# A change to a kernel

A Trainium2 kernel in raw Bass. Each change is traced through the code before it is run; then its result is given, and at the end why.

## The inputs

From the reference program:

~~~python
D_MODEL = 1024
BATCH = 1
SEQ = 256
DEPTH = 2
GRID_W = 64
CTX_LEN = 256
N_MIXERS = 2
N_HYENA = (DEPTH + N_MIXERS - 1) // N_MIXERS
N_MLSTM = DEPTH // N_MIXERS
N_SUB = 3
N_MOD = 3 * N_SUB
D_FF = 2816
NORM_EPS = 1e-6
POS_BASE = 10000.0
HY_ORDER = 2
HY_SHORT = 3
HY_EMB = 33
HY_BANDS = (HY_EMB - 1) // 2
HY_FILT_HIDDEN = 64
HY_DECAY_SLOW = -math.log(1e-2) / 1.5
HY_DECAY_FAST = -math.log(1e-2) / 0.3
ML_INNER = 2 * D_MODEL
ML_HEADS = 4
ML_HEAD_DIM = ML_INNER // ML_HEADS
ML_QKV_BLOCK = 4
ML_CONV = 3
ML_CHUNK = 64
ML_NORM_EPS = 1e-5
ML_FGATE_BIAS_LO = 3.0
ML_FGATE_BIAS_HI = 6.0
kernel_name = 'hyena_mlstm_macaron_dit'
~~~

The reference program's inputs, by name, type and shape:

~~~text
x: float32 [1, 256, 1024]
c: float32 [1, 1024]
ctx: float32 [1, 256, 1024]
c_ctx: float32 [1024]
ada_w: float32 [2, 1024, 9216]
ada_b: float32 [2, 9216]
norm_g: float32 [2, 3, 1024]
final_g: float32 [1024]
ffn_w_in: float32 [2, 2, 1024, 5632]
ffn_w_out: float32 [2, 2, 2816, 1024]
hy_w_in: float32 [1, 1024, 3072]
hy_b_in: float32 [1, 3072]
hy_conv_w: float32 [1, 3, 3072]
hy_conv_b: float32 [1, 3072]
hy_f_w1: float32 [1, 33, 64]
hy_f_b1: float32 [1, 64]
hy_f_w2: float32 [1, 64, 64]
hy_f_b2: float32 [1, 64]
hy_f_w3: float32 [1, 64, 4096]
hy_f_b3: float32 [1, 4096]
hy_f_freq: float32 [1, 2, 64]
hy_log_decay: float32 [1, 2, 2, 1024]
hy_skip: float32 [1, 2, 1024]
hy_w_out: float32 [1, 1024, 1024]
hy_b_out: float32 [1, 1024]
ml_w_up: float32 [1, 1024, 4096]
ml_conv_w: float32 [1, 3, 2048]
ml_conv_b: float32 [1, 2048]
ml_w_q: float32 [1, 512, 4, 4]
ml_w_k: float32 [1, 512, 4, 4]
ml_w_v: float32 [1, 512, 4, 4]
ml_w_gate: float32 [1, 6144, 16]
ml_b_gate: float32 [1, 16]
ml_norm_g: float32 [1, 2048]
ml_skip: float32 [1, 2048]
ml_w_down: float32 [1, 2048, 1024]
~~~

## The kernel

This version passes the check below. Parts that the changes do not touch are left out, as marked.

~~~python
import math
from contextlib import ExitStack
import numpy as np
import concourse.bass as bass
from concourse import mybir
F32 = mybir.dt.float32
F32R = mybir.dt.float32r
ALU = mybir.AluOpType
ACT = mybir.ActivationFunctionType
P = 128
D = 1024
KT = D // P
# ... lines 13 to 39 left out
def column_places():
    at, n = {}, 0
    for name, k in (("norm_g", 48), ("final_g", 8), ("hy_b_in", 24), ("hy_conv_w", 72), ("hy_conv_b", 24),
                    ("hy_skip", 16), ("hy_b_out", 8), ("ml_conv_w", 48), ("ml_conv_b", 16), ("ml_norm_g", 16),
                    ("ml_skip", 16), ("ada_b", 144), ("cond", 16), ("f_freq", 2), ("f_b1", 1), ("f_b2", 1),
                    ("b_gate", 4), ("mean_w", 1), ("eps_norm", 1), ("eps_ml", 1), ("eps_filt", 1),
# ... lines 46 to 49 left out
def build(nc, dram):
    at, n_vec = column_places()
    with ExitStack() as ctx:
# ... lines 53 to 58 left out
        def over(name, shape, offset, dt=F32):
            return nc.alloc_sbuf_tensor_at(name, shape, dt, offset=offset)
# ... lines 61 to 73 left out
        scr_at = place[0]
# ... lines 75 to 80 left out
        mods = fixed("mods", [P, 144, 2])
        mod_cols = mods[:].rearrange("p a b -> p (a b)")
        coef_a = fixed("coef_a", [P, NSUB, KT, 2])
        coef_g = fixed("coef_g", [P, NSUB, KT, 2])
        ident = fixed("ident", [P, P])
        ones = fixed("ones", [P, P])
        cols4 = fixed("cols4", [P, 2, 4])
        cond_pad = fixed("cond_pad", [P, KT, 32])
        rnorm = fixed("rnorm", [P, 2, KT])
        assert place[0] <= nc.sbuf_usable_end, place[0] - nc.sbuf_usable_end
        def col(name, i=0, n=1):
            return vec[:, at[name] + i:at[name] + i + n]
        hidden = scratch
        silu_g = over("silu_g", [P, 2, TOK], tmp_at)
        ada_part = over("ada_part", [P, 512], tmp_at + 4096)
        cond_bc = over("cond_bc", [P, 2, D], ada_at)
        ada_w = over("ada_w", [P, 2, D], ada_at + 8192)
        ada_prod = over("ada_prod", [P, D], scr_at + FT * TOK * 4)
        nrm = scr_at + 32768
        tn = over("tn", [P, 4, TOK], nrm)
        sq = over("sq", [P, 2, TOK], nrm + 8192)
        diag = over("diag", [P, 4, P], nrm + 12288)
        sq_sum = over("sq_sum", [P, TOK], nrm + 14336)
        w3aug = over("w3aug", [P, 2, 2, 512], scr_at)
        edecay = over("edecay", [P, 2, 2, 512], scr_at + 8192)
        fsd = over("fsd", [P, 2, 2, 512], scr_at + 16384)
        dft_f = over("dft_f", [P, 2, 2, P], scr_at + 24576)
        pos = over("pos", [P, KT, LAT], scr_at + 32768)
        window = over("window", [P, 2, 2, 512], w_lo_at + 4 * BLK)
        fmlp = over("fmlp", [P, 4, 256], act_at)
# ... lines 111 to 117 stand in the diff
                  over("ada_in3", [P, 4, 512], kst_at + 16384)[:], over("ada_in4", [P, 4, 512], kst_at + 24576)[:]]
        kst = over("kst", [P, 2, 4, D], kst_at)
        hyp = scratch
        pad = over("pad", [P, 2, 2, 258], tmp_at)
        dft_h = over("dft_h", [P, 2, 2, P], ada_at + 8192)
        dft_i = over("dft_i", [P, 2, 2, 256], ada_at + 10240)
        zt = over("zt", [P, 2, 2, 512], act_at)
        zf = over("zf", [P, 2, 4, 512], act_at + 8192)
        pwa = over("pwa", [P, 2, 512], tmp_at)
        gb = over("gb", [P, KT, 2], tmp_at + 6144)
        pwb = over("pwb", [P, 2, 512], tmp_at + 4096)
        wg4 = over("wg4", [P, 3, IT, 4, 16], kst_at)
        w4 = over("w4", [P, 3, IT, 4], kst_at + 24576)
        v_tok = over("v_tok", [P, 4, INNER], kst_at)
        score = over("score", [P, HEADS, 2, TOK], scr_at)
        xs = over("xs", [P, IT, LAT], scr_at + 16384)
        xc_head = over("xc_head", [P, HT, TOK], scr_at + 32768)
        q_head = over("q_head", [P, HT, LAT], scr_at + 40960)
        xc = over("xc", [P, 2, TOK], scr_at + 45056)
        bd = over("bd", [P, 2, HT, 3, P], ada_at)
        zs = over("zs", [P, IT, LAT], scr_at + 32768)
        row_i = over("row_i", [P, 2, TOK], tmp_at)
        row_f = over("row_f", [P, 2, TOK], tmp_at + 4096)
        row_c = over("row_c", [P, 2, TOK], ada_at)
        row_d = over("row_d", [P, 2, TOK], ada_at + 4096)
        row_e = over("row_e", [P, 2, TOK], ada_at + 8192)
        row_g = over("row_g", [P, 2, TOK], ada_at + 12288)
        gsum = over("gsum", [P, TOK], ada_at + 12288)
        mask = over("mask", [P, 2, P], ada_at + 14336)
        pd = [over("pd0", [P, 2, TOK], tmp_at), over("pd1", [P, 2, TOK], ada_at + 4096)]
# ... lines 148 to 151 left out
        ym = over("ym", [P, IT, LAT], scr_at)
        out_sb = over("out_sb", [P, KT, LAT], scr_at)
        ps = ctx.enter_context(nc.psum_tensor("ps", [P, 8, 512], F32))
# ... lines 155 to 162 left out
        ada_used, ada_evac, ada_cols, ada_mods = sem("ada_used"), sem("ada_evac"), sem("ada_cols"), sem("ada_mods")
# ... lines 164 to 176 left out
        f_pe, f_act, f_dve = sem("filter_pe"), sem("filter_act"), sem("filter_dve")
# ... lines 178 to 194 left out
        hn_norm = sem("hn_norm")
        hn_std, hn_ready, hnt_done, ym_step, ym_ready = (
            sem("hn_std"), sem("hn_ready"), sem("hnt_done"), sem("ym_step"), sem("ym_ready"))
        out_ready = sem("out_ready")
        IN_BEFORE = [0, 11, 15, 26, 37, 45]
        OUT_BLOCKS = [G_FFN[0] + 22, G_HYOUT, G_FFN[1] + 22, G_FFN[2] + 22, G_MLDN, G_FFN[3] + 22]
        OUT_N = [NFO, 4, NFO, NFO, 8, NFO]
        NORM_BLOCKS = [0] + [g + n for g, n in zip(OUT_BLOCKS, OUT_N)]
        def ss_col(n, t, w):
            return ps[:, t:t + w, 0] if n else ps[:, 0, t:t + w]
        def spectrum_banks(u, part):
            return ((6, 7), (4, 0) if u == 3 else (2, 3))[part]
        def spreads(n):
            return n + max(0, min(n, 5) - 2)
        def rb_bank(n):
            return 6 if n else 4
        def turn_bank(st):
            return 4 if st == 1 else 6
        def inv_bank(st):
            return 0 if st == 7 else 4
        SKIP_BANKS = (5, 7, 4, 6)
        ROW = {s: i + 1 for i, s in enumerate(
            ("zero", "gsum0", "gsum1", "i0", "f0", "i1", "f1", "abs", "lf", "cum0", "cum1", "cum2", "cum3", "g",
             "max0", "max1", "max2", "max3", "m"))}
        PE_F = {s: i + 1 for i, s in enumerate(
            ["mlp0", "mlp1", "taps0_0", "taps0_1",
             "taps1_0", "im0", "re0", "taps1_1", "sums0",
             "taps2_0", "im1", "re1", "taps2_1", "sums1",
             "taps3_0", "im2", "re2", "taps3_1", "sums2",
             "sums3", "im3", "re3"])}
# ... lines 225 to 239 stand in the diff
        block = ctx.enter_context(nc.Block())
        @block.sync
        def _(sp):
            def load_w(g, i=0):
                if g >= 2:
                    sp.wait_ge(w_lo_done, g - 1 + 2 * i)
                src = dram["w_stream"][g] if isinstance(i, int) else \
                    dram["w_stream"][bass.ds(g + 2 * i, 1)].rearrange("a p n -> (a p) n")
                sp.dma_start(w_raw[:, g % 2, :], src).then_inc(w_loaded[g % 2], 16)
            def load_pairs(g, n):
                with sp.Fori(0, n) as i:
                    load_w(g, i)
                    load_w(g + 1, i)
            sp.dma_start(fsmall[:], dram["fsmall"]).then_inc(s_mlp, 16)
            sp.dma_start(vec[:], dram["vec"]).then_inc(s_mlp, 16)
            def filter_unit(u):
                if u >= 2:
                    sp.wait_ge(f_pe, PE_F[f"taps{u - 2}_1"])
                    sp.wait_ge(f_act, ACT_F[f"window{u - 2}_1"])
                sp.dma_start(w3aug[0:FILT + 1, u % 2], dram["w3aug"][u]).then_inc(s_w3[u], 16)
                sp.dma_start(edecay[:, u % 2].rearrange("p d c -> p (d c)"),
                             dram["log_decay"][u].to_broadcast([P, 1024])).then_inc(s_decay[u], 16)
            filter_unit(0)
            sp.dma_start(dft_f[:], dram["dft_f"]).then_inc(s_fdft, 16)
            filter_unit(1)
            sp.dma_start(ones[:], dram["ones"]).then_inc(s_const, 16)
            sp.dma_start(ident[:], dram["ident"]).then_inc(s_const, 16)
            filter_unit(2)
            sp.dma_start(h[:], dram["tokens"]).then_inc(s_tok, 16)
            sp.dma_start(pos[:], dram["pos"]).then_inc(s_pos, 16)
# ... lines 270 to 304 left out
        def _(pool):
# ... lines 306 to 341 left out
        def _(act):
            def split_w(g, i=0):
                if g >= N_BLOCKS:
                    return
                act.wait_ge(w_loaded[g % 2], 16 * (g // 2 + 1) + 16 * i)
                if g >= 2:
                    act.wait_ge(w_used, g - 1 + 2 * i)
                act.activation(w_hi[:, g % 2, :], w_raw[:, g % 2, :], ACT.Copy).then_inc(w_hi_done, 1)
            def squares(n, cols):
                act.activation(col("warm"), col("one"), ACT.Sqrt)
# ... lines 352 to 362 left out
                if n < 6:
                    split_w(NORM_BLOCKS[n] + 1)
            def root(n, cols):
                w = (cols.stop - cols.start) // P
                act.wait_ge(ss_done, n + 1)
                act.activation(cols4[:, 0, 0:w], ss_col(n, 0, w), ACT.Sqrt, bias=col("eps_norm")).then_inc(std_ready, 1)
            def affine(n, cols):
                if n == 0:
                    act.wait_ge(ada_mods, 2)
# ... lines 372 to 388 left out
            def ffn_in(f, cols, first_out):
                g0 = G_FFN[f]
                def step(p, i=0):
# ... lines 392 to 394 left out
                    if p == 0:
                        split_w(g0 + 2)
                    act.activation(silu_g[:, :, cols], ps[:, 0:2, cols], ACT.Silu).then_inc(silu_done, 1)
                    if p > 0:
                        split_w(g0 + 2 * p + 2, i)
                    if p == NFI - 1:
                        first_out()
                    split_w(g0 + 2 * p + 3, i)
                if f > 0:
                    act.activation(col("warm"), col("one"), ACT.Silu)
                step(0)
                if f == 0:
                    spectrum_odd(3, 1)
                    spectrum_odd(3, 0)
                    act.activation(rnorm[:].rearrange("p o c -> p (o c)"), ps[:, 5, 16:32], ACT.Sqrt,
                                   bias=col("eps_filt")).then_inc(f_act, 1)
# ... lines 411 to 413 left out
            def out_proj(o, cols, src, first_ready):
# ... lines 415 to 426 left out
                def step(b, i=0):
                    split_w(g0 + b + 2, i)
# ... lines 429 to 444 left out
            act.activation(cond_pad[:, :, 0:2], col("cond", 0, 16).rearrange("p (k c) -> p k c", c=2),
                           ACT.Silu).then_inc(cond_ready, 1)
            def sine(stage):
                act.wait_ge(f_dve, DVE_F[f"arg{stage}_6"])
# ... lines 449 to 453 left out
            def windows(u, t):
                act.wait_ge(f_act, ACT_F[f"decay{u}"])
                if u > 0:
                    act.wait_ge(f_dve, DVE_F[f"taps{u - 1}_1"])
                for dr in range(2):
                    last = act.activation(window[:, dr, t], edecay[:, u % 2, dr], ACT.Exp, scale=col("neg_t", t))
                last.then_inc(f_act, 1)
            def ada_copy(q):
                act.wait_ge(ada_used, 2 * q + 2)
                if q > 0:
                    act.wait_ge(ada_cols, q)
                act.activation(ada_part[:], ps[:, 4, :], ACT.Copy).then_inc(ada_evac, 1)
            def tap_squares(u):
                act.wait_ge(f_dve, DVE_F[f"taps{u}_1"])
                if u > 0:
                    act.wait_ge(f_pe, PE_F[f"sums{u - 1}"])
                act.activation((fsq3 if u == 3 else fsq)[:], (fk3 if u == 3 else fk)[:], ACT.Square).then_inc(f_act, 1)
            def token_squares(b):
                act.wait_ge(h_ready, 2 * b + 2)
                act.activation(sq[:] if b == 3 else hsq[:, b], h[:, 2 * b:2 * b + 2, :], ACT.Square).then_inc(f_act, 1)
            def spectrum_odd(u, part):
                act.wait_ge(f_pe, PE_F[f"{('re', 'im')[part]}{u}"])
                act.activation(kst[:, u // 2, 2 * part + 1, u % 2 * 512:u % 2 * 512 + 512], ps[:, spectrum_banks(u, part)[1], :],
                               ACT.Copy).then_inc(f_act, 1)
            sine(0)
            sine(1)
            decay(0)
            windows(0, 0)
            windows(0, 1)
            decay(1)
            for u in range(3):
                tap_squares(u)
                if u > 0:
                    decay(u + 1)
# ... lines 488 to 505 stand in the diff
                return lambda b, i: hidden[:, bass.ds(2 * b + 4 * i, 2), cols]
            def ffn(f, n, cols):
                first, rest = out_proj(n, cols, hidden_tiles(cols), lambda e, b: e.wait_ge(in_free, 2 * f + b + 1))
                ffn_in(f, cols, first)
                rest()
                squares(n + 1, cols)
            affine(0, ALLC)
            tap_squares(3)
            act.wait_ge(cond_loaded, 16)
            act.activation(cond_bc[:], cond_bc[:], ACT.Silu).then_inc(cond_rows, 1)
            ffn(0, 0, ALLC)
            affine(1, ALLC)
            def hy_in(j, i=0):
                for t in range(2):
                    tile = 2 * j + t
                    if tile == 0:
                        act.wait_ge(pad_zero, 1)
                    if t == 0:
                        act.wait_ge(w_used, G_HYIN + j + 1 + 2 * i)
                    if j > 0:
                        act.wait_ge(conv_step, 3 * (tile - 1) + 12 * i)
                    act.activation(pad[:, t, :, 1:257],
                                   ps[:, 2 * (j % 2) + t, :].rearrange("p (s n) -> p s n", s=2), ACT.Identity,
                                   bias=vec[:, bass.ds(at["hy_b_in"] + tile + 4 * i, 1)]).then_inc(pad_ready, 1)
                if j < 11:
                    split_w(G_HYIN + j + 2, i)
            def turned_in(st):
                act.wait_ge(t_done, st + 1)
                if st >= 2:
                    act.wait_ge(fwd_done, 2 * st - 2)
# ... lines 536 to 546 left out
            for st in range(8):
# ... lines 548 to 554 left out
                if st == 2:
                    split_w(G_HYOUT + 1)
# ... lines 557 to 566 left out
            for j in range(8):
# ... lines 568 to 578 left out
                if j == 0:
                    split_w(G_MLUP + 2)
# ... lines 581 to 584 left out
                if j > 0:
                    split_w(G_MLUP + j + 2)
# ... lines 587 to 601 left out
                if j == 7:
                    split_w(G_MLUP + 10)
# ... lines 604 to 612 left out
            def z_step(z, split=True):
# ... lines 614 to 616 left out
                if split:
                    split_w(G_MLUP + 10 + z)
# ... lines 619 to 621 left out
            split_w(G_MLUP + 11)
            act.wait_ge(row_act, 1)
            act.activation(row_c[R], row_c[R], ACT.Ln, bias=col("one")[R]).then_inc(row_act, 1)
# ... lines 625 to 647 left out
            def deviation(g):
                act.wait_ge(stat_done, 8 * (g + 1))
                act.activation(acols[:, 152 + 4 * g:156 + 4 * g],
                               acols[:, 64 + 8 * g:72 + 8 * g].rearrange("p (a b) -> p a b", b=2)[:, :, 1],
                               ACT.Sqrt, bias=col("eps_ml")).then_inc(hn_std, 1)
# ... lines 653 to 697 left out
        def _(dve):
            def split_w(g, i=0):
                if g >= N_BLOCKS:
                    return
                dve.wait_ge(w_hi_done, g + 1 + 2 * i)
                dve.tensor_tensor(w_lo[:, g % 2, :], w_raw[:, g % 2, :], w_hi[:, g % 2, :].bitcast(F32),
                                  ALU.subtract).then_inc(w_lo_done, 1)
# ... lines 705 to 715 left out
            def ada_bias(q):
                dve.wait_ge(ada_cols, q + 1)
                b = vec[:, bass.ds(at["ada_b"] + 4 * q, 4)].rearrange("p (a b) -> p a b", b=1)
                dve.tensor_tensor(mods[:, bass.ds(4 * q, 4), :], ps[:, 5, 0:8].rearrange("p (a b) -> p a b", b=2),
                                  b.to_broadcast([P, 4, 2]), ALU.add).then_inc(ada_mods, 1)
# ... lines 721 to 730 left out
            def biased(t, n):
                m = mods[:, t:t + n, :]
                b = col("ada_b", t, n).rearrange("p (a b) -> p a b", b=1).to_broadcast([P, n, 2])
                return dve.tensor_tensor(m, m, b, ALU.add)
            def scales(n):
                if n == 0:
                    dve.wait_ge(ada_mods, ADA_PAIRS)
# ... lines 738 to 741 left out
                g = col("norm_g", 8 * n, 8).rearrange("p (a b) -> p a b", b=1).to_broadcast([P, KT, 2])
                dve.scalar_tensor_tensor(coef_a[:, n], mods[:, 24 * n + 8:24 * n + 16, :], 1.0, g,
                                         ALU.add, ALU.mult).then_inc(coef_a_ready, 1)
# ... lines 745 to 765 left out
            def scaled(n, cols, final=False):
# ... lines 767 to 770 left out
                def lo(k):
                    dve.wait_ge(uhi_ready, 8 * n + k + 1)
                    if n == 0 and k == 4:
                        dve.wait_ge(f_pe, PE_F["sums2"])
                    for c, cd in SEQS:
                        if c.start >= cols.start:
                            last = dve.scalar_tensor_tensor(act_lo[:, k, c], tn[:, k % 4, c],
                                                            mods[:, 24 * n + k, cd:cd + 1],
                                                            act_hi[:, k, c].bitcast(F32), ALU.add, ALU.subtract)
                    last.then_inc(u_ready, 1)
                for k in range(KT):
                    if final:
                        dve.scalar_tensor_tensor(out_sb[:, k, :], h[:, k, cols], col("final_g", k),
# ... lines 784 to 803 left out
            def add_squares(n, m, cols):
# ... lines 805 to 807 left out
                dve.tensor_tensor(sq_sum[:, cols], sq[:, 0, cols] if m == 1 else sq_sum[:, cols],
                                  sq[:, m % 2, cols], ALU.add).then_inc(sq_added, 1)
            def ffn_in(f, cols, first_out, c0=0, n_ada=0, between=None):
                g0 = G_FFN[f]
                def step(p, i=0, ada=False):
                    split_w(g0 + 2 * p + 2, i)
# ... lines 814 to 822 left out
                    split_w(g0 + 2 * p + 3, i)
# ... lines 824 to 838 left out
            def out_proj(o, cols):
# ... lines 840 to 851 left out
                def step(b, i=0):
                    split_w(g0 + b + 2, i)
# ... lines 854 to 858 left out
                def rest(c0=None):
# ... lines 860 to 875 left out
                    for m in range(KT):
                        dve.wait_ge(y_done, 8 * o + m + 1)
                        for c, cd in SEQS:
                            if c.start >= cols.start:
                                last = dve.scalar_tensor_tensor(h[:, m, c], ps[:, m, c], coef_g[:, o, m, cd:cd + 1],
                                                                h[:, m, c], ALU.mult, ALU.add)
# ... lines 882 to 890 left out
                    dve.wait_ge(cond_rows, 1)
                ffn_in(f, cols, first, c0, n_ada, between)
                rest(c0 + 4 * NFI if n_ada == NFI else None)
            dve.memset(cond_pad[:], 0.0).then_inc(cond_zero, 1)
            dve.memset(fmlp[FILT:FILT + 1, 3, :], 1.0).then_inc(f_dve, 1)
            dve.wait_ge(s_mlp, 32)
            two_pi = 2 * math.pi
            c1 = 6.28125
            c2 = float(np.float32(np.round((two_pi - c1) * 2 ** 22) / 2 ** 22))
            c3 = float(np.float32(two_pi - c1 - c2))
            pi32 = float(np.nextafter(np.float32(math.pi), np.float32(0)))
            magic = 1.5 * 2 ** 23
            X, N = fmlp[0:FILT, 0, :], fmlp[0:FILT, 1, :]
            for stage in range(2):
                n = DVE_F[f"arg{stage}_0"] - 1
                dve.wait_ge(f_pe, PE_F[f"mlp{stage}"])
                bias = col("f_b1" if stage == 0 else "f_b2")[0:FILT]
                dve.tensor_scalar(X, ps[0:FILT, 2, 0:256], bias, col("f_freq", stage)[0:FILT],
                                  ALU.add, ALU.mult).then_inc(f_dve, 1)
                dve.wait_ge(f_dve, n + 1)
                dve.tensor_scalar(N, X, 1.0 / two_pi, magic, ALU.mult, ALU.add).then_inc(f_dve, 1)
                dve.wait_ge(f_dve, n + 2)
                dve.tensor_scalar(N, N, magic, None, ALU.subtract).then_inc(f_dve, 1)
                dve.wait_ge(f_dve, n + 3)
                dve.scalar_tensor_tensor(X, N, -c1, X, ALU.mult, ALU.add).then_inc(f_dve, 1)
                dve.wait_ge(f_dve, n + 4)
                dve.scalar_tensor_tensor(X, N, -c2, X, ALU.mult, ALU.add).then_inc(f_dve, 1)
                dve.wait_ge(f_dve, n + 5)
                dve.scalar_tensor_tensor(X, N, -c3, X, ALU.mult, ALU.add).then_inc(f_dve, 1)
                dve.wait_ge(f_dve, n + 6)
# ... lines 921 to 927 stand in the diff
                                         ALU.mult, ALU.mult).then_inc(f_dve, 1)
            def sum_diff(u):
                dve.wait_ge(f_dve, DVE_F[f"taps{u}_1"])
                if u > 0:
                    dve.wait_ge(f_pe, PE_F[f"re{u - 1}"])
                k = fk3 if u == 3 else fk
                dve.tensor_tensor(fsd[:, 1], k[:, 0], k[:, 1], ALU.subtract).then_inc(f_dve, 1)
                dve.tensor_tensor(fsd[:, 0], k[:, 0], k[:, 1], ALU.add).then_inc(f_dve, 1)
            def spectrum_out(u, part):
                dve.wait_ge(f_act, ACT_F[f"{('re', 'im')[part]}{u}"])
                even = ps[:, spectrum_banks(u, part)[0], :]
                k = kst[:, u // 2, 2 * part:2 * part + 2, u % 2 * 512:u % 2 * 512 + 512]
                dve.tensor_tensor(k[:, 0], even, k[:, 1], ALU.add)
                dve.tensor_tensor(k[:, 1], even, k[:, 1], ALU.subtract).then_inc(f_dve, 1)
            def add_taps(u):
                dve.wait_ge(f_act, ACT_F[f"squares{u}"])
                q = fsq3 if u == 3 else fsq
                dve.tensor_tensor(q[:, 0], q[:, 0], q[:, 1], ALU.add).then_inc(f_dve, 1)
                dve.wait_ge(f_dve, DVE_F[f"half{u}"])
                dve.tensor_tensor(q[:, 0, 0], q[:, 0, 0], q[:, 0, 1], ALU.add).then_inc(f_dve, 1)
            def add_token_squares(b):
                dve.wait_ge(f_act, ACT_F[f"hsq{b}"])
                dve.tensor_tensor(hsq[:, b - 1], hsq[:, b - 1], sq[:] if b == 3 else hsq[:, b], ALU.add).then_inc(f_dve, 1)
            taps(0, 0)
            taps(0, 1)
            for u in range(3):
                sum_diff(u)
# ... lines 955 to 979 stand in the diff
            add_taps(3)
            def fold_filter_norm():
                spectrum_out(3, 1)
                spectrum_out(3, 0)
                dve.wait_ge(f_act, ACT_F["std"])
                rn = rnorm[:].rearrange("p o c -> p (o c)")
                dve.tensor_tensor(col("hy_skip", 0, 16), col("hy_skip", 0, 16), rn, ALU.mult).then_inc(f_dve, 1)
                dve.reciprocal(rn, rn).then_inc(f_dve, 1)
                dve.wait_ge(f_dve, DVE_F["rstd"])
                for first in (at["hy_conv_w"], at["hy_conv_w"] + 24, at["hy_conv_w"] + 48, at["hy_conv_b"]):
                    w = vec[:, first + 8:first + 24]
                    last = dve.tensor_tensor(w, w, rn, ALU.mult)
                last.then_inc(f_dve, 1)
            ffn(0, 0, ALLC, c0=0, n_ada=NFI, between=fold_filter_norm)
            norm(1, ALLC)
            split_w(G_HYIN + 1)
            dve.memset(pad[:], 0.0).then_inc(pad_zero, 1)
            def conv(dst, t, w0, wn, b0, tile, i, per, step_sem):
                def c(first):
                    return vec[:, bass.ds(first + tile + per * i, 1)]
                n = 3 * tile + 3 * per * i
                dve.tensor_scalar(dst, pad[:, t, :, 1:257], c(w0 + wn), c(b0), ALU.mult, ALU.add).then_inc(step_sem, 1)
                dve.wait_ge(step_sem, n + 1)
                dve.scalar_tensor_tensor(dst, pad[:, t, :, 0:256], c(w0), dst, ALU.mult, ALU.add).then_inc(step_sem, 1)
                dve.wait_ge(step_sem, n + 2)
                dve.scalar_tensor_tensor(dst, pad[:, t, :, 2:258], c(w0 + 2 * wn), dst,
                                         ALU.mult, ALU.add).then_inc(step_sem, 1)
            def hy_in(j, i=0):
                for t in range(2):
                    tile = 2 * j + t
# ... lines 1010 to 1012 left out
                    if tile == 0:
                        split_w(G_HYIN + 2)
                if 0 < j < 11:
                    split_w(G_HYIN + j + 2, i)
# ... lines 1017 to 1020 left out
            dve.wait_ge(f_dve, DVE_F["folded"])
            hy_in(0)
            for u in range(4):
                dve.wait_ge(k_skip, u + 1)
                k = kst[:, u // 2, 0:2, u % 2 * 512:u % 2 * 512 + 512]
                dve.tensor_tensor(k, k, ps[:, SKIP_BANKS[u], :].rearrange("p (a n) -> p a n", a=1).to_broadcast([P, 2, 512]),
                                  ALU.add).then_inc(k_folded, 1)
            gates(1)
            dve.wait_ge(coef_g_ready, 2)
            b_out = col("hy_b_out", 0, 8).rearrange("p (a b) -> p a b", b=1).to_broadcast([P, KT, 2])
            own(dve.tensor_tensor(gb[:], coef_g[:, 1], b_out, ALU.mult))
            dve.wait_ge(hy_step, steps[0])
            for m in range(KT):
                for c, cd in SEQS:
                    ins = dve.tensor_scalar(h[:, m, c], h[:, m, c], gb[:, m, cd:cd + 1], None, ALU.add)
# ... lines 1036 to 1044 left out
            def butterfly(st):
# ... lines 1046 to 1048 left out
                dve.tensor_tensor(z[:, :, 0], ps[:, 0:2, :], z[:, :, 1], ALU.add)
                dve.tensor_tensor(z[:, :, 1], ps[:, 0:2, :], z[:, :, 1], ALU.subtract).then_inc(fwd_evac, 1)
            def pointwise(st):
# ... lines 1052 to 1059 left out
                for part in parts:
# ... lines 1061 to 1070 left out
                    dve.tensor_tensor(zi, zi, b, ALU.add).then_inc(pw_done if part.stop == 512 else pw_half, 1)
# ... lines 1072 to 1088 left out
            split_w(G_HYOUT + 1)
# ... lines 1090 to 1092 left out
            split_w(G_FFN[1] + 1)
            ffn(1, 2, ALLC, c0=52, n_ada=NFI)
            norm(3, ALLC)
            split_w(G_FFN[2] + 1)
            def gate_weights():
# ... lines 1098 to 1103 left out
                for kind in range(3):
                    ins = dve.tensor_tensor(wg4[:, kind, :, 0:2], wg4[:, kind, :, 0:2], wg4[:, kind, :, 2:4], ALU.add)
                ins.then_inc(comb_step, 1)
                dve.wait_ge(comb_step, 2)
                for kind in range(3):
                    ins = dve.tensor_tensor(wg4[:, kind, :, 0], wg4[:, kind, :, 0], wg4[:, kind, :, 1], ALU.add)
                ins.then_inc(comb_step, 1)
                dve.wait_ge(comb_step, 3)
                dve.tensor_tensor(w_comb[:, :, 0], wg4[:, 0, :, 0], wg4[:, 1, :, 0], ALU.add)
# ... lines 1113 to 1115 left out
            split_w(G_MLUP + 1)
            dve.memset(pad[:], 0.0).then_inc(pad_zero, 1)
            dve.memset(gsum[:], 0.0).then_inc(pad_zero, 1)
            for j in range(8):
                for t in range(2):
# ... lines 1121 to 1126 left out
                    if tile == 0:
                        split_w(G_MLUP + 2)
                if j > 0:
                    split_w(G_MLUP + j + 2)
                for t in range(2):
                    tile = 2 * j + t
                    dve.wait_ge(xc_ready, tile + 1)
                    dve.tensor_scalar(xs[:, tile, :], xc_head[:, tile % HT, LATC], col("ml_skip", tile), None,
                                      ALU.mult).then_inc(xs_done, 1)
            split_w(G_MLUP + 10)
# ... lines 1137 to 1143 left out
            for dr in range(2):
                dve.tensor_scalar(row_i[R, dr], ps[R, 4 + 2 * dr, :], col("b_gate", 2 * dr)[R], None,
                                  ALU.add).then_inc(row_dve, 1)
                dve.tensor_scalar(row_f[R, dr], ps[R, 5 + 2 * dr, :], col("b_gate", 2 * dr + 1)[R], None,
                                  ALU.add).then_inc(row_dve, 1)
            dve.wait_ge(row_dve, ROW["f1"])
            dve.scalar_tensor_tensor(row_c[R], row_f[R], -1.0, row_f[R], ALU.mult, ALU.max).then_inc(row_dve, 1)
            split_w(G_MLUP + 11)
# ... lines 1152 to 1167 left out
            scans(row_d, row_f, None, ALU.add, ("cum0", "cum1", "cum2", "cum3"))
# ... lines 1169 to 1171 left out
            split_w(G_MLUP + 12)
            scans(row_e, row_g, True, ALU.max, ("max0", "max1", "max2", "max3"))
            dve.wait_ge(row_dve, ROW["max3"])
            dve.tensor_tensor(row_d[R], row_d[R], row_e[R], ALU.add).then_inc(row_dve, 1)
            split_w(G_MLUP + 13)
# ... lines 1177 to 1193 left out
            def gate_heads(g, halves):
                dve.wait_ge(z_evac, 8)
                for half in halves:
                    c0 = 8 * g + 4 * half
                    for ct in range(c0, c0 + 4):
                        dve.wait_ge(hnt_done, (ct | 1) + 1)
                        dve.scalar_tensor_tensor(ym[:, ct, :], ps[:, 2 + ct // 2 % 4, ct % 2 * 256:ct % 2 * 256 + 256],
                                                 col("ml_norm_g", ct), xs[:, ct, :], ALU.mult, ALU.add).then_inc(ym_step, 1)
                    dve.wait_ge(ym_step, c0 + 4)
                    dve.tensor_tensor(ym[:, c0:c0 + 4], ym[:, c0:c0 + 4], zs[:, c0:c0 + 4], ALU.mult).then_inc(ym_ready, 1)
            for it in range(8):
# ... lines 1205 to 1220 left out
                dve.tensor_tensor(qn[:, 1:2], qn[:, 1:2], qn_b, ALU.add).then_inc(a_dve, 1)
# ... lines 1222 to 1230 left out
                dve.scalar_tensor_tensor(p[:, 0, :], p[:, 1, :], rd[:, 1:2], p[:, 0, :], ALU.mult, ALU.add).then_inc(a_dve, 1)
                if it < 4:
                    split_w(G_MLUP + 14 + it)
# ... lines 1234 to 1247 left out
            split_w(G_FFN[3] + 1)
# ... lines 1249 to 1251 left out
        def _(pe):
            def keep_warm(bank, n):
                for _ in range(n):
                    mm = pe.matmul(ps[0:32, bank, 0:256], cond_pad[:, 0, :],
                                   cond_pad[:].rearrange("p k c -> p (k c)"), start=True, stop=True)
                return mm
# ... lines 1258 to 1326 left out
                j = 2 * q + s
                pe.wait_ge(ada_loaded[j % 5], 16 * (j // 5 + 1))
                for k in range(4):
                    mm = pe.matmul(ps[32 * k:32 * k + 32, 4, :], cond_pad[:, 4 * s + k, :], ada_in[j % 5][:, k, :],
                                   start=s == 0, stop=s == 1)
                mm.then_inc(ada_used, 1)
            def ada_pair(q):
                ada_half(q, 0)
                ada_half(q, 1)
            def ada_turn(q):
                pe.wait_ge(ada_evac, q + 1)
                if not isinstance(q, int) or q > 0:
                    pe.wait_ge(ada_mods, q)
                for t in range(4):
                    mm = pe.matmul(ps[:, 5, 2 * t:2 * t + 2], ada_part[:, t * P:t * P + P], col("cond_sel", 0, 2),
                                   start=True, stop=True)
                mm.then_inc(ada_cols, 1)
            def square_sums(n, cols):
                w = (cols.stop - cols.start) // P
                def column(t, x, start):
                    c = slice(cols.start + t * P, cols.start + t * P + P)
                    return pe.matmul(ss_col(n, t, 1), x[:, c], col("mean_w"), start=start, stop=not start)
                for t in range(w):
                    if w == 4 and t == 0:
                        pe.wait_ge(sq_half, n)
                    elif t == w - 2:
                        pe.wait_ge(sq_ready, 8 * n)
                    column(t, sq[:, 1], True)
                pe.wait_ge(sq_added, 6 * n)
                for t in range(w):
# ... lines 1357 to 1367 stand in the diff
                pe.wait_ge(diag_ready, spreads(n) + 1)
                if 2 <= n <= 4:
                    pe.matmul(ps[:, rb_bank(n), CTXC], ones[:], diag[:, 0:2, :], start=True, stop=True).then_inc(rb_ready, 1)
                    pe.wait_ge(diag_ready, spreads(n) + 2)
                    pe.matmul(ps[:, 4, LATC], ones[:], diag[:, 2:4, :], start=True, stop=True).then_inc(rb_ready, 1)
                else:
                    pe.matmul(ps[:, rb_bank(n), cols], ones[:], diag[:, 0:w, :], start=True, stop=True).then_inc(rb_ready, 1)
            def skip_rows(u):
                if u == 0:
                    pe.wait_ge(f_dve, DVE_F["skip"])
                for ct in range(4):
                    mm = pe.matmul(ps[:, SKIP_BANKS[u], ct * P:ct * P + P],
                                   col("hy_skip", 4 * u + ct).to_broadcast([P, P]), ident[:], start=True, stop=True)
                mm.then_inc(k_skip, 1)
            def chain(n, cols):
                pe.wait_ge(h_ready, 8 * n + 6)
                if n == 1:
                    keep_warm(5, 1).then_inc(w_used, 1)
                    skip_rows(0)
                else:
                    keep_warm(5, 3).then_inc(w_used, 1)
                square_sums(n, cols)
                if n == 1:
                    skip_rows(1)
                else:
                    keep_warm(7, 2)
                rms_rows(n, cols)
                if n == 1:
                    skip_rows(2)
                else:
                    keep_warm(7, 1 if 2 <= n <= 4 else 2)
            def ffn_in(f, n, cols):
                g0 = G_FFN[f]
                def step(p, i=0):
                    pe.wait_ge(silu_done, NFI * f + p + i)
                    if p == 1 and f == 0:
                        pe.wait_ge(f_act, ACT_F["im3"])
# ... lines 1405 to 1408 left out
                if f == 0:
                    pe.wait_ge(ada_mods, 4)
                    sums(3)
# ... lines 1412 to 1417 left out
            def out_proj(o, cols, between=None):
                g0, nb = OUT_BLOCKS[o], OUT_N[o]
                f = {0: 0, 2: 1, 3: 2, 5: 3}.get(o)
                if o == 0:
                    pe.wait_ge(f_act, ACT_F["std"])
# ... lines 1423 to 1472 left out
            keep_warm(7, 1)
            pe.wait_ge(s_mlp, 32)
            pe.matmul(ps[0:FILT, 2, 0:256], fsmall[0:EMB, 0:FILT], fsmall[0:EMB, FILT:FILT + 256],
                      start=True, stop=True).then_inc(f_pe, 1)
            keep_warm(7, 8)
            pe.wait_ge(f_act, ACT_F["sin0"])
            pe.matmul(ps[0:FILT, 2, 0:256], fsmall[0:FILT, FILT + 256:FILT + 320], fmlp[0:FILT, 2, :],
                      start=True, stop=True).then_inc(f_pe, 1)
            def taps(u, t):
                if u == 0:
                    pe.wait_ge(f_act, ACT_F["sin1"])
                elif t == 0:
                    pe.wait_ge(f_dve, DVE_F[f"taps{u - 1}_0"])
                else:
                    pe.wait_ge(f_dve, DVE_F[f"im{u - 1}"])
                pe.wait_ge(s_w3[u], 16)
                for dr in range(2):
                    mm = pe.matmul(ps[:, 2 * t + dr, :], fmlp[0:FILT + 1, 3, t * P:t * P + P],
                                   w3aug[0:FILT + 1, u % 2, dr], start=True, stop=True)
                mm.then_inc(f_pe, 1)
            def spectrum(u, part):
                pe.wait_ge(f_dve, DVE_F[("sum", "diff")[part] + str(u)])
                if u == 0:
                    pe.wait_ge(s_fdft, 16)
                for t in range(2):
                    mm = pe.matmul(ps[:, spectrum_banks(u, part)[t], :], dft_f[:, part, t, :], fsd[:, part, t], start=True, stop=True)
                mm.then_inc(f_pe, 1)
            def sums(u):
                pe.wait_ge(f_dve, DVE_F[f"all{u}"])
                for ct in range(4):
                    c = 16 + 4 * u + ct
                    mm = pe.matmul(ps[:, 5, c:c + 1], (fsq3 if u == 3 else fsq)[:, 0, 0, ct * P:ct * P + P], col("one"),
                                   start=True, stop=True)
                mm.then_inc(f_pe, 1)
            keep_warm(7, 8)
            taps(0, 0)
            taps(0, 1)
# ... lines 1510 to 1528 stand in the diff
                if j >= 2:
                    pe.wait_ge(pad_ready, 2 * j - 2 + 4 * i)
                in_block(G_HYIN + j, i, 2 * (j % 2), ALLC)
            in_pair(G_HYIN, ALLC, 1)
            skip_rows(3)
            with pe.Fori(0, 4) as i:
                hy_in(2, i)
                hy_in(3, i)
            def turn(st):
                o, s, c = st // 4, st // 2 % 2, st % 2
                if o == 0:
                    pe.wait_ge(conv_step, 24)
                else:
                    pe.wait_ge(z_done, st - 3)
                if st > 1:
                    pe.wait_ge(t_evac, st)
                elif st == 0:
                    pe.wait_ge(k_folded, 4)
                for t in range(2):
                    for ct in range(4):
                        n = slice(s * 256 + t, s * 256 + 256, 2)
                        mm = pe.transpose(ps[:, turn_bank(st) + t, ct * P:ct * P + P], hyp[:, 4 * c + ct, n], ident[:])
                mm.then_inc(t_done, 1)
            def forward(st):
                pe.wait_ge(t_evac, st + 1)
                if st == 0:
                    pe.wait_ge(s_dft, 32)
                for t in (1, 0) if st else (0, 1):
                    if st == 0:
                        if t == 1:
                            pe.wait_ge(pad_ready, 24)
                    elif t == 1:
                        pe.wait_ge(odd_ready, st)
                    else:
                        if st == 1:
                            keep_warm(5, 2)
# ... lines 1565 to 1589 left out
            keep_warm(1, 2)
            for st in range(9):
# ... lines 1592 to 1595 left out
                if st == 1:
                    keep_warm(5, 3)
# ... lines 1598 to 1664 left out
            for r in (2, 3, 0, 1):
                if r == 0:
                    pe.wait_ge(sc_evac, HEADS)
                mm = pe.matmul(ps[R, 4 + r, :], col("gate_sel", 4 * r, 4), gsum[:], start=True, stop=True)
# ... lines 1669 to 1781 left out
def lay_out(x, c, ctx, c_ctx, ada_w, ada_b, norm_g, final_g, ffn_w_in, ffn_w_out, hy_w_in, hy_b_in, hy_conv_w,
# ... lines 1783 to 1831 left out
    vec[:, at["mean_w"]] = 1.0 / D
# ... lines 1833 to 1881 left out
~~~

## The check

Each version is built for the chip and then run in the instruction-level simulator with its race detector on. The run must end, and the outputs must be finite and agree with the reference within bounds. A version can fail by a data race, a semaphore race, a deadlock, NaN or inf, wrong values, a read of memory that it has not written, or a refusal by the build. The simulator fills memory that was never written with NaN and refuses most reads of bytes that still belong to an earlier tile. The race detector takes semaphore waits and drains, with what follows from them, as order. Queue order serves between TensorE's matmuls and transposes, except in the row-tile case below; on another engine it does not order a compute instruction's write after an earlier compute instruction's read, whatever the distance. It also counts as data races, when nothing orders them, two engines on one PSUM bank and 32-partition quadrant, reads included; two matmuls from different row tiles of one tiling mode into one bank and quadrant; and two Pool instructions in which different Q7 cores both read or both write the same 16 partitions, the cores being counted from each operand's start partition. A wait on an engine's compute instruction covers its earlier compute instructions. Most reads of SBUF or PSUM bytes last written under another tensor's name are refused, padding included.

## Change 1, to the kernel above

~~~diff
--- before.py
+++ after.py
@@ -111,7 +111,7 @@
         fk = over("fk", [P, 2, 2, 512], act_at + 4096)
         hsq = over("hsq", [P, 3, 2, TOK], act_at + 12288)
         fsq = over("fsq", [P, 2, 2, 512], act_at + 24576)
-        fk3 = over("fk3", [P, 2, 2, 512], scr_at)
+        fk3 = over("fk3", [P, 2, 2, 512], scr_at)[:].rearrange("p t d n -> p d t n")
         fsq3 = over("fsq3", [P, 2, 2, 512], scr_at + 8192)
         fsmall = over("fsmall", [P, 384], tmp_at)
         ada_in = [ada_raw[:, 0], ada_raw[:, 1], over("ada_in2", [P, 4, 512], w_hi_at + 4 * BLK)[:],
@@ -225,15 +225,15 @@
         ACT_F = {s: i + 1 for i, s in enumerate(
             ["sin0", "sin1", "decay0", "window0_0", "window0_1", "decay1",
              "squares0", "window1_0", "im0", "window1_1", "re0",
-             "squares1", "decay2", "window2_0", "im1", "window2_1", "re1",
-             "squares2", "decay3", "window3_0", "im2", "window3_1", "re2", "hsq0", "hsq1", "hsq2",
-             "hsq3", "squares3", "im3", "re3", "std"])}
+             "squares1", "decay2", "window2_0", "im1", "window2_1", "re1", "hsq0", "hsq1", "hsq2",
+             "squares2", "decay3", "window3_0", "hsq3", "im2", "window3_1", "re2",
+             "squares3", "im3", "re3", "std"])}
         DVE_F = {s: i + 1 for i, s in enumerate(
             ["ones_row"] + [f"arg{g}_{k}" for g in range(2) for k in range(7)]
             + ["taps0_0", "taps0_1", "diff0", "sum0", "half0", "all0", "im0",
                "taps1_0", "re0", "taps1_1", "diff1", "sum1", "half1", "all1", "im1",
-               "taps2_0", "re1", "taps2_1", "diff2", "sum2", "half2", "all2", "im2",
-               "taps3_0", "hadd0", "hadd1", "re2", "taps3_1", "diff3", "sum3", "half3", "all3", "im3",
+               "taps2_0", "re1", "taps2_1", "diff2", "sum2", "half2", "all2", "taps3_0", "hadd0", "im2",
+               "hadd1", "hadd2", "taps3_1", "re2", "diff3", "sum3", "half3", "all3", "im3",
                "re3", "skip", "rstd", "folded"])}
         A_STEPS = 9
         R = slice(0, HEADS)
@@ -488,18 +488,20 @@
                 windows(u + 1, 0)
                 if u == 2:
                     ada_copy(2)
+                    token_squares(3)
                 spectrum_odd(u, 1)
                 windows(u + 1, 1)
+                if u == 2:
+                    split_w(0)
+                    ada_copy(3)
                 spectrum_odd(u, 0)
+                if u == 1:
+                    token_squares(0)
+                    token_squares(1)
+                    token_squares(2)
                 if u < 2:
                     ada_copy(u)
             act.activation(col("warm"), col("one"), ACT.Sqrt)
-            token_squares(0)
-            token_squares(1)
-            token_squares(2)
-            token_squares(3)
-            split_w(0)
-            ada_copy(3)
             root(0, ALLC)
             split_w(1)
             def hidden_tiles(cols):
@@ -921,7 +923,7 @@
                 dve.tensor_scalar(X, X, pi32, -pi32, ALU.min, ALU.max).then_inc(f_dve, 1)
             def taps(u, t):
                 dve.wait_ge(f_act, ACT_F[f"window{u}_{t}"])
-                dve.wait_ge(f_pe, PE_F[f"taps{u}_{1 if u == 3 else t}"])
+                dve.wait_ge(f_pe, PE_F[f"taps{u}_{t}"])
                 k = fk3 if u == 3 else fk
                 dve.tensor_tensor(k[:, 0, t], ps[:, 2 * t, :], window[:, 0, t], ALU.mult)
                 dve.scalar_tensor_tensor(k[:, 1, t], ps[:, 2 * t + 1, :], col("tap_mask", t), window[:, 1, t],
@@ -955,25 +957,30 @@
                 if u > 0:
                     ada_bias(u - 1)
                 add_taps(u)
-                spectrum_out(u, 1)
-                if u == 2:
+                if u == 1:
                     dve.wait_ge(s_tok, 16)
                     dve.wait_ge(s_pos, 16)
                     for m in range(KT):
                         dve.tensor_tensor(h[:, m, LATC], h[:, m, LATC], pos[:, m, :], ALU.add).then_inc(h_ready, 1)
-                taps(u + 1, 0)
                 if u == 2:
+                    taps(3, 0)
                     add_token_squares(1)
+                    spectrum_out(2, 1)
                     add_token_squares(3)
-                spectrum_out(u, 0)
-                if u < 2:
+                    dve.wait_ge(f_dve, DVE_F["hadd1"])
+                    dve.tensor_tensor(hsq[:, 0], hsq[:, 0], hsq[:, 2], ALU.add).then_inc(f_dve, 1)
+                    ada_bias(2)
+                    split_w(0)
+                    taps(3, 1)
+                    spectrum_out(2, 0)
+                else:
+                    spectrum_out(u, 1)
+                    taps(u + 1, 0)
+                    spectrum_out(u, 0)
                     taps(u + 1, 1)
-            ada_bias(2)
-            split_w(0)
             rms_diag(0, ALLC)
             ada_bias(3)
             scales(0)
-            taps(3, 1)
             scaled(0, ALLC)
             split_w(1)
             sum_diff(3)
@@ -1357,11 +1364,11 @@
                     mm = column(t, sq_sum, False)
                 mm.then_inc(ss_done, 1)
             def token_square_sums():
-                pe.wait_ge(f_dve, DVE_F["hadd1"])
+                pe.wait_ge(f_dve, DVE_F["hadd2"])
                 for t in range(4):
-                    for i in range(4):
-                        mm = pe.matmul(ss_col(0, t, 1), hsq[:, i // 2 * 2, i % 2, t * P:t * P + P], col("mean_w"),
-                                       start=i == 0, stop=i == 3)
+                    for i in range(2):
+                        mm = pe.matmul(ss_col(0, t, 1), hsq[:, 0, i, t * P:t * P + P], col("mean_w"),
+                                       start=i == 0, stop=i == 1)
                 mm.then_inc(ss_done, 1)
             def rms_rows(n, cols):
                 w = (cols.stop - cols.start) // P
@@ -1510,19 +1517,26 @@
             for u in range(3):
                 taps(u + 1, 0)
                 spectrum(u, 1)
+                if u == 2:
+                    ada_turn(2)
+                    ada_pair(3)
                 spectrum(u, 0)
                 taps(u + 1, 1)
                 if u < 2:
                     ada_pair(u)
-                sums(u)
-                ada_turn(u)
-                if u > 0:
-                    ada_pair(u + 1)
+                    sums(u)
+                    ada_turn(u)
+                if u == 1:
+                    ada_pair(2)
             token_square_sums()
+            keep_warm(4, 1)
             ada_turn(3)
+            keep_warm(4, 1)
             pe.wait_ge(s_const, 32)
             rms_rows(0, ALLC)
-            keep_warm(7, 3)
+            pe.wait_ge(ada_mods, 4)
+            sums(2)
+            keep_warm(7, 1)
             ffn_in(0, 0, ALLC)
             out_proj(0, ALLC)
             def hy_in(j, i=0):
~~~

### Trace

1. The hunks in order.
 - `fk3` becomes a permuted view of scr_at+0..8192, stored as [t][d][n].
 - `ACT_F` and `DVE_F` are reordered, and `hadd2` is new.
 - ACT: token squares 0-2 move into u=1. `token_squares(3)`, `split_w(0)` and `ada_copy(3)` move into u=2.
 - DVE `taps`: the wait for u=3 becomes `taps{u}_{t}`.
 - DVE loop: the position add moves to u=1. `ada_bias(2)`, `split_w(0)` and `taps(3, 1)` move into u=2.
 - `token_square_sums`: two matmuls per column on `hsq[:, 0]`, bank 0, waiting for `hadd2`.
 - PE loop: `ada_turn(2)` and `ada_pair(3)` go between im2 and re2. Two `keep_warm(4, 1)` are added, and `sums(2)` moves behind `rms_rows` with a wait `ada_mods` 4.

2. Do the name tables match issue order? ACT at u=1 issues squares1, decay2, window2_0, im1, window2_1, re1, hsq0, hsq1, hsq2. At u=2 it issues squares2, decay3, window3_0, hsq3, im2, window3_1, re2, and later squares3. `ada_copy` and `split_w` increment other semaphores. This equals `ACT_F`. DVE at u=2 issues diff2, sum2, half2, all2, taps3_0, hadd0, im2, hadd1, hadd2, taps3_1, re2, then diff3. This equals `DVE_F`. PE still issues taps3_0, im2, re2, taps3_1, sums2, sums3, as `PE_F` says.

3. Does fk3 overwrite live w3aug? `w3aug` slot 0 (u=2) is scr+0..4096 and slot 1 (u=3) is scr+4096..8192. In the new layout t=0 fills exactly slot 0, and t=1 fills slot 1. DVE `taps(3, 0)` waits for PE taps3_0, which is later in PE order than taps2_1, the last reader of slot 0. `taps(3, 1)` waits for taps3_1, the last reader of slot 1. The DMAs into both slots were awaited by PE through `s_w3[u]`, so they are covered too. The consumers `k[:, 0, t]`, `k[:, 0]` and `fk3[:]` have at most three free dimensions with equal shapes. The name stays "fk3".

4. Tokens. SP issues tokens and pos after `filter_unit(2)`, which waits only for taps0_1 and window0_1, so the DVE wait at u=1 makes no cycle. `token_squares(2)` waits for `h_ready` 6 and block 3 waits for 8; both are met by the u=1 loop of eight increments. DVE hadd0 forms hsq0+hsq1, and hadd1 forms hsq2+sq after `hsq3`. The third add waits for `DVE_F["hadd1"]`, which covers hadd0. All eight tiles end up in `hsq[:, 0, 0:2]`, and the two matmuls i=0,1 sum them.

5. Banks 0-3, 6 and 7. taps3_1 writes banks 2 and 3 after DVE im2, which itself waited for ACT im2, the reader of bank 3. re2 writes 6 and 7 after sum2, later than DVE re1. `token_square_sums` writes bank 0 after hadd2, which follows DVE taps3_0, the last reader of banks 0 and 1. These are ordered.

6. Bank 5. `ada_turn(2)` waits for `ada_mods` 2, after `ada_bias(1)`'s read. `ada_turn(3)` waits for `ada_mods` 3. `sums(2)` writes columns 24..27 of the same bank, where `ada_bias(3)` reads 0:8. The new `pe.wait_ge(ada_mods, 4)` orders the two. Can that wait hang? `ada_bias(3)` needs `ada_cols` 4 and follows `rms_diag(0)`, both of which depend only on earlier PE work. DVE `lo(4)` needs sums2, but comes after `ada_bias(3)`. ACT squares3 needs sums2 as well, and PE does not need squares3 before it. There is no cycle.

7. Bank 4, with one moved writer and two new ones. Writer one is `ada_pair(3)`: `pe.matmul(ps[32 * k:32 * k + 32, 4, :]...`, preceded by `ada_turn(2)`, which waits for `ada_evac` 3, so `ada_copy(2)` is complete. `ada_half(3, 1)` raises `ada_used` to 8. The reader is ACT `ada_copy(3)`: `act.activation(ada_part[:], ps[:, 4, :], ACT.Copy).then_inc(ada_evac, 1)`, after waits `ada_used` 8 and `ada_cols` 3.

8. Then PE issues re2, taps3_1, `token_square_sums()` and the first `keep_warm(4, 1)`. The latter is `pe.matmul(ps[0:32, bank, 0:256], ...start=True, stop=True)`: it writes bank 4, quadrant 0, columns 0..255. `keep_warm` holds no wait. Is `ada_copy(3)` finished by then? The only wait for `ada_evac` 4 is in `ada_turn(3)`, which is issued after this first `keep_warm`.

9. Is there an indirect order? PE's waits between `ada_pair(3)` and the `keep_warm` are sum2, `DVE_F["im2"]`, `s_w3[3]` and `DVE_F["hadd2"]`. hadd2 is the furthest of these on DVE. Before it DVE waited for ACT window3_0, hsq1, im2 and hsq3. In ACT order these all come before window3_1, `split_w(0)` and `ada_copy(3)`. DVE `split_w(0)` waits for `w_hi_done` 1, but it stands after hadd2, and even that ACT instruction precedes `ada_copy(3)`. DVE taps3_1 needs window3_1 and is also after hadd2. So no chain leads from `ada_copy(3)`'s completion to the first `keep_warm`.

10. Consequence: a PE write and an ACT read share bank 4, quadrant 0, unordered. The Trainium skill's page on PSUM makes two engines on one bank and quadrant a collision, and asks for a semaphore guard by bank and quadrant. If the matmul lands first, `ada_part` rows 0..31 also receive warm-up products, which would spoil modulation columns 12..15. ACT must meanwhile do window3_1 and a whole `split_w(0)` before its copy, so the write can easily come first. The second `keep_warm(4, 1)` follows the wait `ada_evac` 4, and its later overwrite by `rms_rows` into bank 4 is in PE order.

11. The remaining moved accesses. `window` shares bytes at w_lo_at+4*BLK with the second w_lo slot. DVE `split_w(1)` comes after taps3_1, through `diag_ready` to PE and `rb_ready` back; the waits inside `scaled` are in left-out lines, though `uhi_ready` is printed. `ada_in2` is read by `ada_half(3, 1)`, and ACT `split_w(1)` comes after `root`, which waits for `ss_done`, later in PE order. kst for u=2 overlays ada_in3 and ada_in4, whose last halves j=3 and j=4 precede PE im2. `lo(4)` still guards `fsq` with sums2. None of these adds a fault.

12. Weighing. The tables, the fk3 overlay, bank 5 and the waits hold. The first `keep_warm(4, 1)` has no order against `ada_copy(3)` in the printed lines. A detector that goes by waits should report it on any schedule, before output values are compared. Wrong modulation values would be the secondary symptom. The forecast is a data race on PSUM bank 4.

Verdict before the run: it fails with a data race (chance of passing: 3 in 100).

### Result

The version failed with a data race.

~~~text
PsumBankConflict: PSUM bank conflict (core 0): PE WRITE(ps) and the earlier Activation READ(ps) both use PSUM bank 4, partitions 0-31, and nothing orders them: the earlier instruction is Activation instruction #40 and engine PE is only synchronized with Activation instructions through #36.
Prior Instruction I-533 : ACT Activation wait:S[ada_cols]>=3 out=[dt.float32@ada_part_67_set:[[512, 128], [1, 512]]] in=[dt.float32@ps_set+2048:[[4096, 128], [1, 512]], 0, 1, 0] func=ActivationFunctionType.Copy  update:S[ada_evac]++1
Current Instruction I-4522 :  PE Matmult out=[dt.float32@ps_set+2048:[[4096, 32], [1, 256]]] in=[dt.float32@cond_pad_64_set:[[256, 128], [1, 256]], dt.float32@cond_pad_64_set:[[256, 128], [1, 32]]] start_tensor_calc=True stop_tensor_calc=True tile_size=(128, 32) tile_position=(0, 0) 
~~~

## Trying a fix

Steps 8 to 10 found it: the PE write is the first `keep_warm(4, 1)`, the Activation read (#40, waiting for `ada_cols` 3) is `ada_copy(3)`, and PE is synchronized only through #36. The filler must not depend on that copy. Bank 1 serves: its last reader, DVE `taps(3, 0)`, precedes the hadd2 that PE awaits.

~~~diff
--- before.py
+++ after.py
@@ -1530,5 +1530,5 @@
                     ada_pair(2)
             token_square_sums()
-            keep_warm(4, 1)
+            keep_warm(1, 1)
             ada_turn(3)
             keep_warm(4, 1)
~~~

The filler now writes bank 1, which DVE `taps(3, 0)` last read before hadd2; the later users of the bank follow on PE. The token sums lie in bank 0 and stay untouched. The second `keep_warm(4, 1)` follows the `ada_evac` 4 wait in `ada_turn(3)`, so it can stay. No count or space changes. The remaining risk is a second fault among the moved steps that this one hid, or a bank 1 user in a left-out line. Chance of passing: 87 in 100.

The patched version passed the check.

The pass confirms that bank 1 is free for the early filler and that no second fault was hidden; it tests no hunk alone, and the patched version was not run on a chip. The patch cures the fault and adds no wait. "The filler must not depend on that copy" is too strong: a wait for `ada_evac` 4 before it would also order the pair. Bank 1 rests partly on left-out lines.

## Why change 1 failed

The deciding rule is in the Trainium skill's PSUM page: two engines on one bank and quadrant need an order. Before the change no `keep_warm` stood between `token_square_sums()` and `ada_turn(3)`, whose own wait covered the copy.

A chip could be harmed too (not run): the page reports collisions as an error with wrong read data, and an early matmul would replace rows 0 to 31 of columns 0 to 255.

The trace in hindsight. Steps 7 to 10 decided it, and the message names the same pair.

Step 10 is false in "would spoil modulation columns 12..15": the warm-up writes columns 0..255, while `ada_turn` takes slices `t * P` for t = 0..3, so only t = 0 and 1 are touched, that is columns 12 and 13.

Step 11 rested partly on left-out lines inside `scaled` and the `diag_ready` chain. The pass of the patched version clears the table order, the fk3 overlay, the `ada_mods` wait and the remaining bank uses for the checker.

To carry over. When a PSUM access is added or moved ahead of a call that carries a wait for another engine, check that no access of that engine to the same bank and quadrant is covered only by that later wait.
